# A change to a kernel

A Trainium2 kernel in raw Bass. Each change is traced through the code before it is run; then its result is given, and at the end why.

## The inputs

From the reference program:

~~~python
D_MODEL = 1024
BATCH = 1
SEQ = 1024
DEPTH = 1
D_MIX = D_MODEL
D_CONV = D_MIX // 2
CONV_GROUPS = 8
D_GLA = D_MIX - D_CONV
GLA_HEADS = 4
HEAD_V = D_GLA // GLA_HEADS
HEAD_K = HEAD_V // 2
D_GLA_K = GLA_HEADS * HEAD_K
GATE_RANK = 16
GATE_NORMALIZER = 16.0
CHUNK = 64
D_FF = 2816
CONV_WIDTH = 3
EPS = 1e-6
SPLIT_SIZES = (D_CONV, D_CONV, D_CONV,
               D_GLA_K, D_GLA_K, D_GLA, D_GLA,
               GATE_RANK, GATE_RANK)
D_IN = sum(SPLIT_SIZES)
N_MIXERS = 2
RMS_EPS = 1e-6
MLA_HEADS = 8
QK_NOPE_DIM = 128
QK_ROPE_DIM = 64
V_HEAD_DIM = 128
Q_LORA_RANK = 384
KV_LORA_RANK = 256
ROPE_THETA = 10000.0
Q_BLOCK = 128
MLA_WIDTH = MLA_HEADS * V_HEAD_DIM
MLA_QK_DIM = QK_NOPE_DIM + QK_ROPE_DIM
MLA_IN_WIDTH = Q_LORA_RANK + KV_LORA_RANK + QK_ROPE_DIM + MLA_WIDTH
HYENA_WIDTH = D_MODEL
HYENA_ORDER = 2
SHORT_CONV = 3
POS_EMB_DIM = 33
POS_BANDS = (POS_EMB_DIM - 1) // 2
FILTER_HIDDEN = 64
N_DIRS = 2
DECAY_TARGET = 1e-2
FAST_DECAY_PCT = 0.3
def setup_inputs(seed=0):
    out = dict(first_inputs(seed))
    for name, value in second_inputs(seed + 1).items():
        if name != "x":
            out[name + "_2"] = value
    return out
def setup_inputs(seed=0):
    import zlib
    import numpy as np
    out = dict(_drawn_inputs(seed))
    spreads = {}
    factors = {'gate_bias_fwd': 4.613,
     'gate_bias_bwd': 4.299,
     'l0_norm_2': 8.0,
     'l0_q_norm_2': 8.0,
     'l0_kv_norm_2': 8.0,
     'final_norm_2': 5.9}
    for name, (base, spread) in spreads.items():
        noise = np.random.default_rng([zlib.crc32(name.encode()), seed]).standard_normal(out[name].shape)
        drawn = base * np.exp(spread * noise) if base else spread * noise
        out[name] = jnp.asarray(drawn.astype(out[name].dtype))
    for name, factor in factors.items():
        out[name] = (out[name] * factor).astype(out[name].dtype)
    return out
~~~

## The kernel

This version passes the check below. Parts that the changes do not touch are left out, as marked.

~~~python
from contextlib import ExitStack
import concourse.bass as bass
from concourse import mybir
ACT = mybir.ActivationFunctionType
ALU = mybir.AluOpType
AX = mybir.AxisListType
F32 = mybir.dt.float32
F32R = mybir.dt.float32r
U8 = mybir.dt.uint8
P = 128
T = 1024
HT = 512
D = 1024
KT = D // P
# ... lines 15 to 18 left out
CH = 64
NCH = T // CH
DMA = 16
EPS = 1e-6
MH = 8
ROPE = 64
QR, KVR = 384, 256
QT, KVT = QR // P, KVR // P
CT = QT + KVT
SOFT = (P + ROPE) ** -0.5
RING = 3
# ... lines 30 to 32 left out
U_FF = 33
U_LOOP = U_FF + 4
U_L0 = 99
U_ATT = 113
U_LAST = 125
NU = 133
C_PRE, C_POST, C_FPRE, C_FPOST, C_L0, C_FIN = (KT * n for n in range(6))
# ... lines 40 to 42 left out
C_CA = C_BIAS + HEADS
C_CF = C_CA + 12
C_LOW = C_CF + 6 * FT
NC = C_LOW + 1
def block_kernel(nc, xT, w_units, cols, w_gate, cos_t, sin_t, ident_t, mask_t, outT):
    ctx = ExitStack()
    with ctx:
        def sem(name):
            return ctx.enter_context(nc.semaphore(name))
        def sb(name, shape, dt=F32):
            return ctx.enter_context(nc.sbuf_tensor(name, shape, dt))
        def over(*tensors):
            with ExitStack() as s:
                return [s.enter_context(nc.sbuf_tensor(*t)) for t in tensors]
        mix = nc.dram_tensor("mix", (12 * P, T), F32, kind="Internal").ap()
        resid1 = nc.dram_tensor("resid1", (KT, P, T), F32, kind="Internal").ap()
        resid2 = nc.dram_tensor("resid2", (KT, P, T), F32, kind="Internal").ap()
        gates = nc.dram_tensor("gates", (MH, P, T), F32, kind="Internal").ap()
        heads = nc.dram_tensor("heads", (MH, P, T), F32, kind="Internal").ap()
        col = sb("col", [P, NC])
        idn = sb("idn", [P, P])
        ones = sb("ones", [P, P])
# ... lines 65 to 69 left out
        rstd = sb("rstd", [P, T])
        root = sb("root", [P, T])
        sq = sb("sq", [P, 2, T])
        stat = sb("stat", [P, 4, 4])
        xin, = over(("xin", [P, KT, T], F32))
        spill, sgo, gc, gb, conv, prod = over(
            ("spill", [P, 3, T], F32), ("sgo", [P, T], F32), ("gc", [P, T], F32), ("gb", [P, T], F32),
            ("conv", [P, T], F32), ("prod", [P, T + 2], F32))
        qd, kd, vt, _s, scf, scb, ty, qk1 = over(
            ("qd", [P, T], F32), ("kd", [P, T], F32), ("vt", [P, T], F32), ("pad1", [P, T], F32),
            ("scf", [P, HT], F32), ("scb", [P, HT], F32), ("ty", [P, T], F32), ("qk1", [P, 2, T], F32))
        yo, = over(("yo", [P, KT, T], F32))
        ch, gspill = over(("ch", [P, CT, T], F32R), ("gspill", [P, 3, T], F32))
        _c, qnh, qnl, qps = over(("pad2", [P, CT, T], F32), ("qnh", [P, 2, HT], F32R),
                                 ("qnl", [P, 2, HT], F32R), ("qps", [P, 2, HT], F32R))
        sb("region1", [P, 8 * T + 8])
        hh, hl = over(("hh", [P, KT, T], F32R), ("hl", [P, KT, T], F32R))
        ybh, ybl, qk0, ko, kot, vv, spv1 = over(
            ("ybh", [P, 4, T], F32R), ("ybl", [P, 4, T], F32R), ("qk0", [P, 2, T], F32), ("ko", [P, T], F32),
            ("kot", [P, T], F32), ("vv", [P, 2, T], F32), ("spv1", [P, NCH, P], F32))
# ... lines 90 to 96 stand in the diff
            ("m01", [P, T], F32), ("lr", [32, T], F32), ("wg", [32, HEADS, P], F32))
        _y, _z, spv0, sc0, dec = over(
            ("pad3", [P, 8, T], F32), ("pad4", [P, HEADS, T], F32), ("spv0", [P, NCH, P], F32),
            ("sc0", [P, T], F32), ("dec", [P, 2, NCH], F32))
        _w, xr = over(("pad5", [P, 12, T], F32), ("xr", [P, 2, T], F32))
        ah, al, cc, uu = over(("ah", [P, 4, T], F32R), ("al", [P, 4, T], F32R), ("cc", [P, 2, T], F32),
                              ("uu", [P, 2, T + 2], F32))
        kph, kpl, cost, sint, cl, cq, acc = over(
            ("kph", [P, T], F32R), ("kpl", [P, T], F32R), ("cost", [P, T], F32), ("sint", [P, T], F32),
            ("cl", [P, CT, T], F32R), ("cq", [P, CT, T], F32), ("acc", [P, T], F32))
        _a, _b, knh, knl, rope, qhi = over(
            ("pad6", [P, 4, T], F32), ("pad7", [P, CT, T], F32), ("knh", [P, 2, T], F32R),
            ("knl", [P, 2, T], F32R), ("rope", [P, 2, HT], F32), ("qhi", [P, HT], F32R))
        sb("region3", [P, 15 * T + 8])
        psum = ctx.enter_context(nc.psum_tensor("psum", [P, 8, HT], F32))
        def bank(n):
# ... lines 113 to 125 stand in the diff
        root_ready, rstd_ready, evac = sem("root_ready"), sem("rstd_ready"), sem("evac")
        go_silu, spilled = sem("go_silu"), [sem(f"spilled{j}") for j in range(3)]
        gate_done, gate_fn, la_ready, cum_ready = sem("gate_done"), sem("gate_fn"), sem("la_ready"), sem("cum_ready")
        prod_ready, conv_mid, conv_sum = sem("prod_ready"), sem("conv_mid"), sem("conv_sum")
        ya_hi, ya_lo = sem("ya_hi"), sem("ya_lo")
        q_in, k_in, v_in, g_in = sem("q_in"), sem("k_in"), sem("v_in"), sem("g_in")
        exp_qk, to_last, exp_last, prep_done = sem("exp_qk"), sem("to_last"), sem("exp_last"), sem("prep_done")
        kout_ready = sem("kout_ready")
        kt_done, vt_done, kot_ready, vv_ready = sem("kt_done"), sem("vt_done"), sem("kot_ready"), sem("vv_ready")
        kv_done, state_step, sc_done, sc_masked = sem("kv_done"), sem("state_step"), sem("sc_done"), sem("sc_masked")
        sc_ready, o_done, osq_ready, osum_done = sem("sc_ready"), sem("o_done"), sem("osq_ready"), sem("osum_done")
        oroot, o_norm, yb_hi, yb_lo = sem("oroot"), sem("o_norm"), sem("yb_hi"), sem("yb_lo")
        acc_step, sum_done = sem("acc_step"), sem("sum_done")
        xr_in, res_scaled, res_ready, res_out = [sem("xr_in0"), sem("xr_in1")], sem("res_scaled"), sem("res_ready"), sem("res_out")
        yo_zero, up_evac, tap_sum = sem("yo_zero"), sem("up_evac"), sem("tap_sum")
        act_silu, a_mul, a_hi, a_lo = sem("act_silu"), sem("a_mul"), sem("a_hi"), sem("a_lo")
        down_done, down_evac = sem("down_done"), sem("down_evac")
        rope_in, rope_part, kp_sum, kp_hi, kp_lo = sem("rope_in"), sem("rope_part"), sem("kp_sum"), sem("kp_hi"), sem("kp_lo")
        csq_ready, cacc_step, csum_done, c_root, c_rstd = sem("csq_ready"), sem("cacc_step"), sem("csum_done"), sem("c_root"), sem("c_rstd")
        c_norm, c_hi, c_lo = sem("c_norm"), sem("c_hi"), sem("c_lo")
        gate_silu, gate_out = sem("gate_silu"), [sem(f"gate_out{j}") for j in range(3)]
        piece_done, piece_hi, piece_out = sem("piece_done"), sem("piece_hi"), sem("piece_out")
        qp_part, qp_sum, qp_hi, qp_lo = sem("qp_part"), sem("qp_sum"), sem("qp_hi"), sem("qp_lo")
        s_done, s_max, s_bias, s_exp = sem("s_done"), sem("s_max"), sem("s_bias"), sem("s_exp")
        s_inv, p_ready, t_done, pt_hi, pt_lo = sem("s_inv"), sem("p_ready"), sem("t_done"), sem("pt_hi"), sem("pt_lo")
# ... lines 151 to 156 stand in the diff
            if not isinstance(v, int) or v > 0:
                eng.wait_ge(s, v)
        PIECES = (
            ((1, 0, "N1", 6), (2, 0, "R1", 7), (2, 1, "V0", 7), (3, 0, "V1", 6), (3, 1, "K0", 7), (4, 0, "V2", 6),
# ... lines 161 to 163 left out
        PAIR = len(PIECES[0]) + len(PIECES[1])
        def pieces(pair, par, step, place, last):
            base, found = pair * PAIR + (len(AHEAD) + len(PIECES[0]) * par), []
            for j, (at, where, kind, bk) in enumerate(PIECES[par]):
                if (at, where) == (step, place) and not (last and par and kind in AHEAD):
# ... lines 169 to 171 left out
        def out_of_6(pair, par, step):
            last = max(j for j, p in enumerate(PIECES[par]) if p[0] <= step and p[3] == 6)
            return pair * PAIR + (len(AHEAD) + len(PIECES[0]) * par) + last + 1
        @block.sync
        def _(sync):
            def load(u, s, reuse):
                if reuse is not None:
                    sync.wait_ge(w_split, reuse)
                sync.dma_start(wstage[:, s], w_units[u]).then_inc(w_loaded[s], DMA)
            for u in range(STG):
                load(u, u, None)
            main = (NU - STG) // STG
            with sync.Fori(0, main) as i:
                for j in range(STG):
# ... lines 186 to 191 stand in the diff
            pool.memset(epsc[:, :], EPS).then_inc(ones_set, 1)
            pool.memset(m01[:, :], 1.0).then_inc(m01_set, 1)
            pool.wait_ge(m01_set, 1)
            chunks = m01[:, :].rearrange("p (n c) -> p n c", c=CH)
# ... lines 196 to 199 left out
            def split(u, s, slot_, loaded, used):
                pool.wait_ge(w_loaded[s], loaded)
                if used is not None:
                    pool.wait_ge(unit_done, used)
                pool.tensor_tensor(wh[:, slot_], wstage[:, s], ones[:, :].unsqueeze(1).to_broadcast([P, 8, P]),
                                   ALU.mult).then_inc(w_high, 1)
                pool.wait_ge(w_high, u + 1)
                pool.tensor_tensor(wl[:, slot_], wstage[:, s], wh[:, slot_].bitcast(F32),
                                   ALU.subtract).then_inc(w_split, 1)
            for u in range(6):
                split(u, u % STG, u % RING, DMA * (u // STG + 1), u - RING + 1 if u >= RING else None)
            main = NU // 6
            with pool.Fori(1, main) as i:
                for j in range(6):
                    split(i * 6 + j, j % STG, j % RING, i * (3 * DMA) + DMA * (j // STG + 1),
# ... lines 215 to 220 stand in the diff
            def products(out, wslot, b, x, xk, start, stop):
                for n, (w, part) in enumerate(SPLIT):
                    for half in range(2):
                        t = slice(half * HT, half * HT + HT)
                        mm = pe.matmul(out[:, t], w[:, wslot, b, :], x[part][:, xk, t],
                                       start=start and n == 0, stop=stop and n == 2)
                return mm
            def unit(out, wslot, x):
# ... lines 229 to 240 stand in the diff
                for half in range(2):
                    t = slice(half * HT, half * HT + HT)
                    mm = pe.matmul(out[:, t], ones[:, :], x[:, t], start=start, stop=stop)
                return mm
# ... lines 245 to 251 stand in the diff
                    if isinstance(i, int):
                        if j == 2:
                            pe.wait_ge(evac, 1)
                    else:
                        pe.wait_ge(evac, i * 3 + (j - 1))
                    unit(slot((1 + j) % 3), (1 + j) % 3, H)
# ... lines 258 to 264 stand in the diff
                    t = slice(half * HT, half * HT + HT)
                    mm = pe.matmul(slot((13 + g) % 3)[:, t], wg[:, g, :], lr[:, t], start=True, stop=True)
                mm.then_inc(gate_done, 1)
            with pe.Fori(0, 4) as j:
                for r in range(3):
                    pe.wait_ge(w_split, j * 3 + (U_CONV + r + 1))
                    pe.wait_ge(evac, j * 3 + (15 + r))
                    unit(slot((17 + r) % 3), (U_CONV + r) % RING, H)
            def gla_scores(h):
# ... lines 274 to 277 left out
                else:
                    pe.wait_ge(evac, 29)
# ... lines 280 to 306 left out
            def gla_output(h):
# ... lines 308 to 322 left out
                sums(slot(0), sq[:, 0, :]).then_inc(osum_done, 1)
# ... lines 324 to 329 left out
            def out_unit(m, wslot, pslot):
                pe.wait_ge(w_split, m + (U_OUT + 1))
                if not isinstance(m, int):
                    pe.wait_ge(evac, m + 27)
                for k, (x, xk) in enumerate(Y):
# ... lines 335 to 339 left out
                    mm = products(slot(pslot), wslot, k, x, xk, k == 0, k == KT - 1)
                mm.then_inc(unit_done, 1)
            out_unit(0, U_OUT % RING, 1)
            out_unit(1, (U_OUT + 1) % RING, 2)
            with pe.Fori(0, 2) as i:
                for r in range(3):
# ... lines 346 to 359 stand in the diff
                pe.wait_ge(a_lo, groups * 2 + 2)
                for m in range(KT):
                    if not isinstance(groups, int) or groups or m >= 2:
                        pe.wait_ge(down_evac, groups * KT + (m - 1))
                    for kk in range(2):
                        mm = products(slot(2 + m % 2), (wslot + kk) % RING, m, (ah, al), 2 * buf + kk,
# ... lines 366 to 368 left out
                    else:
                        mm.then_inc(unit_done, 2)
            def ff_group(i, d, first):
                base = i * 12 + (U_LOOP + 6 * d)
                for j in range(4):
                    pe.wait_ge(w_split, base + (j + 1))
                    pe.wait_ge(up_evac, i * 8 + (4 * (1 + d) + j - 1))
                    unit(slot(j % 2), (U_LOOP + j) % RING, H)
                if first:
                    pe.wait_ge(root_ready, 3)
                down(base + 4, d % 2, i * 2 + d)
            ff_group(0, 0, True)
            ff_group(0, 1, False)
            with pe.Fori(1, 5) as i:
                ff_group(i, 0, False)
                ff_group(i, 1, False)
# ... lines 385 to 395 stand in the diff
                unit(slot(j % 3), j % RING, H)
            def gate_unit(m, r):
                pe.wait_ge(w_split, m + (U_L0 + 7))
                pe.wait_ge(evac, m + 41)
                unit(slot(r), r, H)
            pe.wait_ge(root_ready, 5)
            for m in range(2):
                gate_unit(m, m)
            for n in range(2):
                pe.wait_ge(cacc_step, (QT, CT)[n])
                if n:
                    pe.wait_ge(c_root, 1)
                sums(slot(3), acc[:, :]).then_inc(csum_done, 1)
# ... lines 409 to 411 left out
            pe.wait_ge(evac, 51)
            pe.wait_ge(c_lo, CT)
# ... lines 414 to 421 left out
            def piece(number, kind, bk, out_before, pair, par):
                ahead = kind in AHEAD
                u = U_ATT + (1 if kind[0] == "V" else (2, 3)[par] if ahead else 2 * par)
                pe.wait_ge(w_split, pair * 3 + (u + 1))
                wait(pe, piece_out, out_before)
                if bk == 6:
                    wait(pe, og_ready, pair * 4 + (2 * par - (1 if kind == "N1" else 0)))
                half = int(kind[1])
# ... lines 430 to 443 left out
                mm.then_inc(piece_done, 1)
            def scores(pair, par, n):
                c = pair * 16 + (8 * par + n)
                g, q = n // 4, slice(n % 4 * P, n % 4 * P + P)
                wait(pe, s_exp, c - 1)
                if n % 4 == 0:
                    wait(pe, piece_out, pair * PAIR + (len(AHEAD) + len(PIECES[0]) * par + 2 * g))
                    pe.wait_ge(qp_lo, pair * 4 + (2 * par + g + 1))
                for half in range(2):
                    t = slice(half * HT, half * HT + HT)
                    for m, (a, b) in enumerate(((qnh, knh[:, par]), (qnh, knl[:, par]), (qnl, knh[:, par]),
                                                (qps, kph), (qps, kpl))):
                        mm = pe.matmul(slot(n % 2)[:, t], a[:, g, q], b[:, t], start=m == 0, stop=m == 4)
                        if (half, m) == (0, 0) and (n == 3 or (n == 6 and par == 0)):
                            mm.then_inc(unit_done, 1)
                mm.then_inc(s_done, 1)
# ... lines 460 to 466 left out
            def weigh(pair, par, g, out_before):
                pe.wait_ge(pt_lo, pair * 16 + (8 * par + 4 * g + 4))
                pe.wait_ge(piece_out, out_before)
                wait(pe, og_ready, pair * 4 + (2 * par + g))
# ... lines 471 to 476 left out
            def head_pair(pair, first, last):
                for par in range(2):
                    for n in range(8):
                        scores(pair, par, n)
                        before = (pair, 0) if par else (pair - 1, 1)
                        for todo_piece in pieces(pair, par, n, 0, last):
# ... lines 483 to 485 left out
                        if n == 6:
                            weigh(pair, par, 0, out_of_6(pair, par, 6 if not (last and par) else 2))
# ... lines 488 to 491 left out
                        for todo_piece in pieces(pair, par, n, 1, last):
                            piece(*todo_piece, pair, par)
            for number, kind in enumerate(AHEAD):
                piece(number, kind, 7, number, -1, 1)
            head_pair(0, True, False)
# ... lines 497 to 519 stand in the diff
            act.dma_start(idn[:, :], ident_t).then_inc(const_in, DMA)
            act.dma_start(rstd[:, 0:2 * P], mask_t).then_inc(const_in, DMA)
            def high_and_square(src, gain, n, k):
                act.activation(hh[:, k, :], src, ACT.Copy, scale=col[:, gain + k:gain + k + 1]).then_inc(h_hi, 1)
                if n * KT + k >= 2:
                    act.wait_ge(sq_used, n * KT + k - 1)
# ... lines 526 to 532 stand in the diff
            act.wait_ge(sq_used, KT)
            act.wait_ge(ones_set, 1)
            take_root(root[:, :], slot(3), D, None, root_ready)
            def spills(i):
                for j in range(3):
                    act.wait_ge(evac, i * 3 + (j + 2))
# ... lines 539 to 544 left out
            act.wait_ge(rstd_ready, 1)
            for g in range(HEADS):
                z = sq[:, g % 2, :]
                act.wait_ge(evac, 14 + g)
                if g:
                    act.wait_ge(la_ready, g)
                act.activation(root[:, :], z, ACT.Abs).then_inc(gate_fn, 1)
                act.wait_ge(gate_fn, 3 * g + 1)
                act.activation(root[:, :], root[:, :], ACT.Exp, scale=-1.0).then_inc(gate_fn, 1)
                act.wait_ge(gate_fn, 3 * g + 2)
                act.activation(root[:, :], root[:, :], ACT.Ln, bias=1.0).then_inc(gate_fn, 1)
# ... lines 556 to 570 left out
            with act.Fori(0, 4) as j:
                act.wait_ge(prod_ready, j + 1)
                act.activation(conv[:, :], prod[:, 1:T + 1], ACT.Copy,
                               scale=col[:, bass.ds(j * 3 + (C_CA + 1), 1)]).then_inc(conv_mid, 1)
                act.wait_ge(conv_sum, j * 3 + 3)
                act.activation(yah[:, j, :], conv[:, :], ACT.Copy).then_inc(ya_hi, 1)
            def decay_k(h):
                act.wait_ge(cum_ready, 2 * h + 2)
                last = cum[:, h, :].rearrange("p (n c) -> p n c", c=CH)
# ... lines 580 to 582 left out
                act.activation(ko[:, :], ko[:, :], ACT.Exp, scale=1 / 16).then_inc(exp_last, 1)
            def decay_q(h):
                e1, e2 = ((qk0, qk1)[h % 2][:, n, :] for n in range(2))
                if h < 2:
                    act.wait_ge(unit_done, U_OUT)
                act.activation(e1, cum[:, h, :], ACT.Exp, scale=1 / 16)
                act.activation(e2, cum[:, h, :], ACT.Exp, scale=-1 / 16).then_inc(exp_qk, 1)
            def turned_kv(h):
# ... lines 591 to 593 left out
                act.activation(kot[:, :], slot(1), ACT.Copy).then_inc(kot_ready, 1)
# ... lines 595 to 598 left out
                act.activation(vv[:, h % 2, :], slot(1), ACT.Copy).then_inc(vv_ready, 1)
# ... lines 600 to 665 left out
            for k in range(2):
                act.dma_start(xr[:, k, :], resid1[k]).then_inc(xr_in[k], DMA)
            for m in range(KT):
# ... lines 669 to 671 left out
                act.activation(sq[:, m % 2, :], yo[:, m, :], ACT.Square).then_inc(fsq_ready, 1)
            act.wait_ge(sum_done, 2)
# ... lines 674 to 678 left out
            act.activation(kph[:, :], root[:, :], ACT.Copy).then_inc(kp_hi, 1)
            for n in range(CT):
                act.wait_ge(evac, 39 + n)
                if n >= 2:
                    act.wait_ge(cacc_step, n - 1)
                act.activation(sq[:, n % 2, :], cq[:, n, :], ACT.Square).then_inc(csq_ready, 1)
            def gate_tile(m, r):
                act.wait_ge(evac, m + 44)
# ... lines 687 to 689 left out
            for n in range(2):
# ... lines 691 to 695 left out
                for k in (range(QT), range(QT, CT))[n]:
# ... lines 697 to 699 left out
                    act.activation(ch[:, k, :], cq[:, k, :], ACT.Copy).then_inc(c_hi, 1)
# ... lines 701 to 704 left out
            def piece(number, kind, bk, out_before, pair, par):
                if kind[0] == "R":
                    g = int(kind[1])
                    act.wait_ge(qp_sum, pair * 4 + (2 * par + g + (3 if kind in AHEAD else 1)))
                    act.activation(qhi[:, :], rope[:, 0, :], ACT.Copy).then_inc(qp_hi, 1)
                    return
                act.wait_ge(piece_done, number + 1)
                half = int(kind[1])
# ... lines 713 to 718 left out
                act.activation(out, bank(bk), ACT.Copy).then_inc(piece_hi, 1)
            def normalise(pair, par, n):
                c = pair * 16 + (8 * par + n)
                act.wait_ge(s_inv, c + 1)
                act.activation(pp[:, n % 4, :], pp[:, n % 4, :], ACT.Copy,
                               scale=stat[:, n % 4, 3:4]).then_inc(p_ready, 1)
            def exponents(pair, par, n):
# ... lines 726 to 728 left out
                act.activation(pp[:, n % 4, :], slot(n % 2), ACT.Exp, bias=stat[:, n % 4, 1:2], scale=SOFT,
                               accum_out=stat[:, n % 4, 2:3]).then_inc(s_exp, 1)
            def turned(pair, par, n):
                act.wait_ge(t_done, pair * 16 + (8 * par + n + 1))
                q = slice(n % 4 * P, n % 4 * P + P)
                act.activation(pth[:, :, q], slot(2).rearrange("p (k q) -> p k q", k=TT),
                               ACT.Copy).then_inc(pt_hi, 1)
            def fetch_gate(pair, par, g):
# ... lines 737 to 742 stand in the diff
                   .then_inc(head_out[g], DMA)
            def head_pair(pair, first, last):
                for par in range(2):
                    before = (pair, 0) if par else (pair - 1, 1)
                    for n in range(8):
# ... lines 748 to 752 left out
                        for todo_piece in pieces(pair, par, n, 0, last):
# ... lines 754 to 758 left out
                        for todo_piece in pieces(pair, par, n, 1, last):
                            piece(*todo_piece, pair, par)
                        if n == 3:
                            if not (first and par == 0):
# ... lines 763 to 770 stand in the diff
            with act.Fori(1, 3) as pair:
# ... lines 772 to 805 stand in the diff
            f32 = lambda ap: ap.bitcast(F32)
            def inverse(n):
                dve.wait_ge(root_ready, n)
                dve.reciprocal(rstd[:, :], root[:, :]).then_inc(rstd_ready, 1)
                dve.wait_ge(rstd_ready, n)
            def low_of(src, gain, n, k):
                dve.wait_ge(h_hi, n * KT + k + 1)
                dve.scalar_tensor_tensor(hl[:, k, :], src, col[:, gain + k:gain + k + 1], f32(hh[:, k, :]),
                                         ALU.mult, ALU.subtract).then_inc(h_lo, 1)
            def scaled(out, src, signal):
# ... lines 816 to 822 stand in the diff
            dve.wait_ge(mask_set, 4)
            inverse(1)
            dve.wait_ge(unit_done, 1)
            scaled(lr[:, :], slot(0)[0:32, :], evac)
            dve.memset(prod[:, 0:1], 0.0)
            dve.memset(prod[:, T + 1:T + 2], 0.0).then_inc(pad_set, 1)
            def spills(i):
                for j in range(3):
                    dve.wait_ge(unit_done, i * 3 + (j + 2))
                    if not isinstance(i, int):
                        dve.wait_ge(spilled[j], i * DMA)
                    scaled(spill[:, j, :], slot((1 + j) % 3), evac)
# ... lines 835 to 838 left out
            for g in range(HEADS):
                z = sq[:, g % 2, :]
                dve.wait_ge(gate_done, g + 1)
                dve.tensor_scalar(z, slot((13 + g) % 3), col[:, C_BIAS + g:C_BIAS + g + 1], None,
                                  ALU.add).then_inc(evac, 1)
                dve.wait_ge(gate_fn, 3 * g + 3)
                dve.scalar_tensor_tensor(z, z, 0.0, root[:, :], ALU.min, ALU.subtract).then_inc(la_ready, 1)
                dve.wait_ge(la_ready, g + 1)
                dve.tensor_tensor_scan(cum[0:CH, g, :], m01[0:CH, :], z[0:CH, :], 0.0, ALU.mult,
                                       ALU.add).then_inc(cum_ready, 1)
                dve.tensor_tensor_scan(cum[CH:P, g, ::-1], m01[CH:P, ::-1], z[CH:P, ::-1], 0.0, ALU.mult,
                                       ALU.add).then_inc(cum_ready, 1)
            dve.wait_ge(pad_set, 1)
            with dve.Fori(0, 4) as j:
                tap = lambda n: col[:, bass.ds(j * 3 + (C_CA + n), 1)]
                dve.wait_ge(unit_done, j * 3 + (U_CONV + 1))
                scaled(gc[:, :], slot(2), evac)
                dve.wait_ge(unit_done, j * 3 + (U_CONV + 2))
                scaled(prod[:, 1:T + 1], slot(0), evac)
                dve.wait_ge(evac, j * 3 + 19)
                dve.tensor_tensor(prod[:, 1:T + 1], prod[:, 1:T + 1], gc[:, :], ALU.mult).then_inc(prod_ready, 1)
                dve.wait_ge(prod_ready, j + 1)
                dve.wait_ge(conv_mid, j + 1)
                dve.scalar_tensor_tensor(conv[:, :], prod[:, 0:T], tap(0), conv[:, :], ALU.mult,
                                         ALU.add).then_inc(conv_sum, 1)
                dve.wait_ge(conv_sum, j * 3 + 1)
                dve.scalar_tensor_tensor(conv[:, :], prod[:, 2:T + 2], tap(2), conv[:, :], ALU.mult,
                                         ALU.add).then_inc(conv_sum, 1)
                dve.wait_ge(unit_done, j * 3 + (U_CONV + 3))
                scaled(gb[:, :], slot(1), evac)
                dve.wait_ge(evac, j * 3 + 20)
                dve.wait_ge(conv_sum, j * 3 + 2)
                dve.tensor_tensor(conv[:, :], conv[:, :], gb[:, :], ALU.mult).then_inc(conv_sum, 1)
# ... lines 872 to 875 left out
            dve.wait_ge(unit_done, U_OUT)
# ... lines 877 to 881 left out
            def prepare_k(h):
# ... lines 883 to 892 left out
                dve.tensor_tensor(ko[:, :], kd[:, :], ko[:, :], ALU.mult).then_inc(kout_ready, 1)
# ... lines 894 to 948 left out
            def add_squares(out, src, m, signal, count):
                if m == 0:
                    dve.tensor_copy(out, src).then_inc(signal, 1)
                else:
                    dve.wait_ge(signal, count)
                    dve.tensor_tensor(out, out, src, ALU.add).then_inc(signal, 1)
# ... lines 955 to 1057 left out
            for n in range(2):
# ... lines 1059 to 1062 left out
                for k in (range(QT), range(QT, CT))[n]:
                    dve.scalar_tensor_tensor(cq[:, k, :], cq[:, k, :], col[:, C_CN + k:C_CN + k + 1],
                                             root[:, :], ALU.mult, ALU.mult).then_inc(c_norm, 1)
                    dve.wait_ge(c_hi, k + 1)
                    dve.tensor_tensor(cl[:, k, :], cq[:, k, :], f32(ch[:, k, :]), ALU.subtract).then_inc(c_lo, 1)
            for m in range(2, KT):
                gate_tile(m)
            def low(dst, src, high_, count, wait, signal):
                dve.wait_ge(wait, count)
                dve.tensor_tensor(dst, src, f32(high_), ALU.subtract).then_inc(signal, 1)
            def piece(number, kind, bk, out_before, pair, par):
                half = int(kind[1])
                if kind[0] == "R":
                    t = slice(half * HT, half * HT + HT)
                    c = pair * 4 + (2 * par + half + (3 if kind in AHEAD else 1))
                    dve.wait_ge(piece_done, number + 1)
# ... lines 1079 to 1082 left out
                    dve.scalar_tensor_tensor(qps[:, half, :], f32(qhi[:, :]), col[:, C_LOW:C_LOW + 1],
                                             rope[:, 0, :], ALU.mult, ALU.add).then_inc(qp_lo, 1)
                    return
                if kind[0] == "K":
                    part = slice(half * HT, half * HT + HT)
# ... lines 1088 to 1099 left out
            def maxima(pair, par, n):
                c = pair * 16 + (8 * par + n)
                dve.wait_ge(s_done, c + 1)
                dve.reduce_max(stat[:, n % 4, 0:1], slot(n % 2), AX.X).then_inc(s_max, 1)
                dve.wait_ge(s_max, c + 1)
                dve.tensor_scalar(stat[:, n % 4, 1:2], stat[:, n % 4, 0:1], -SOFT, None,
                                  ALU.mult).then_inc(s_bias, 1)
            def inverse_sum(pair, par, n):
                c = pair * 16 + (8 * par + n)
                dve.wait_ge(s_exp, c + 1)
                dve.reciprocal(stat[:, n % 4, 3:4], stat[:, n % 4, 2:3]).then_inc(s_inv, 1)
# ... lines 1111 to 1114 left out
            def gated(pair, par, g):
                dve.wait_ge(pv_done, pair * 4 + (2 * par + g + 1))
                dve.wait_ge(gate_in[g], pair * (2 * DMA) + DMA * (par + 1))
                wait(dve, head_out[g], pair * (2 * DMA) + DMA * par)
                t = slice(g * HT, g * HT + HT)
                dve.tensor_tensor(root[:, t], bank(6), rstd[:, t], ALU.mult).then_inc(og_ready, 1)
            def head_pair(pair, first, last):
                for par in range(2):
                    before = (pair, 0) if par else (pair - 1, 1)
                    for n in range(8):
                        maxima(pair, par, n)
                        for todo_piece in pieces(pair, par, n, 0, last):
                            piece(*todo_piece, pair, par)
                        if n == 2 and not (first and par == 0):
                            gated(*before, 1)
                        if n == 6:
                            gated(pair, par, 0)
                        if n >= 2:
                            turned(pair, par, n - 2)
                        elif not (first and par == 0):
                            turned(*before, n + 6)
# ... lines 1136 to 1141 stand in the diff
            with dve.Fori(1, 3) as pair:
# ... lines 1143 to 1164 stand in the diff
    def blocks(parts):
        return np.stack(parts, 1)
    r = lambda a, b: np.arange(a, b)
    w = inputs["w_in"][0]
    gbc, gcc, gvc, q, k, v, go, lr = 0, 512, 1024, 1536, 1792, 2048, 2560, 3072
    ranks = np.zeros((D, P), w.dtype)
# ... lines 1171 to 1249 left out
    out = nc.dram_tensor("outT", (KT, P, T), F32, kind="ExternalOutput").ap()
    block_kernel(nc, outT=out, **args)
# ... lines 1252 to 1254 left out
~~~

## The check

Each version is built for the chip and then run in the instruction-level simulator with its race detector on. The run must end, and the outputs must be finite and agree with the reference within bounds. A version can fail by a data race, a semaphore race, a deadlock, NaN or inf, wrong values, a read of memory that it has not written, or a refusal by the build. The simulator fills memory that was never written with NaN and refuses most reads of bytes that still belong to an earlier tile. The race detector takes semaphore waits and drains, with what follows from them, as order. Queue order serves between TensorE's matmuls and transposes, except in the row-tile case below; on another engine it does not order a compute instruction's write after an earlier compute instruction's read, whatever the distance. It also counts as data races, when nothing orders them, two engines on one PSUM bank and 32-partition quadrant, reads included; two matmuls from different row tiles of one tiling mode into one bank and quadrant; and two Pool instructions in which different Q7 cores both read or both write the same 16 partitions, the cores being counted from each operand's start partition. A wait on an engine's compute instruction covers its earlier compute instructions. Most reads of SBUF or PSUM bytes last written under another tensor's name are refused, padding included.

## Change 1, to the kernel above

~~~diff
--- before.py
+++ after.py
@@ -90,7 +90,7 @@
         pth, ptl, vh, vl, pp = over(
             ("pth", [P, TT, HT], F32R), ("ptl", [P, TT, HT], F32R), ("vh", [P, TT, 2 * P], F32R),
             ("vl", [P, TT, 2 * P], F32R), ("pp", [P, 4, T], F32))
-        oh, ol = over(("oh", [P, KT, T], F32R), ("ol", [P, KT, T], F32R))
+        y3, res = over(("y3", [P, KT, T], F32), ("res", [P, KT, T], F32))
         sb("region2", [P, 16 * T])
         yah, yal, cum, m01, lr, wg = over(
             ("yah", [P, 4, T], F32R), ("yal", [P, 4, T], F32R), ("cum", [P, HEADS, T], F32),
@@ -113,13 +113,19 @@
             return psum[:, n, :]
         def slot(n):
             return psum[:, 2 * n:2 * n + 2, :].rearrange("p a b -> p (a b)")
+        def head_parts(k):
+            if k < CT:
+                return ch[:, k, :], cl[:, k, :]
+            if k < CT + 2:
+                return knh[:, k - CT, :], knl[:, k - CT, :]
+            return kph[:, :], kpl[:, :]
         def chunk_kv(c):
             q = c // 2
             return bank(4 + 2 * (c % 2) + q // 4)[:, q % 4 * P:q % 4 * P + P]
         w_loaded = [sem(f"w_loaded{i}") for i in range(STG)]
         w_high, w_split = sem("w_high"), sem("w_split")
         unit_done = sem("unit_done")
-        const_in, x_in = sem("const_in"), [sem(f"x_in{k}") for k in range(KT)]
+        col_in, const_in, x_in = sem("col_in"), sem("const_in"), [sem(f"x_in{k}") for k in range(KT)]
         ones_set, m01_set, pad_set = sem("ones_set"), sem("m01_set"), sem("pad_set")
         mask_set = sem("mask_set")
         h_hi, h_lo, sq_ready, sq_used = sem("h_hi"), sem("h_lo"), sem("sq_ready"), sem("sq_used")
@@ -151,6 +157,8 @@
         pv_done, og_ready = sem("pv_done"), sem("og_ready")
         gate_in, head_out = [sem(f"gate_in{g}") for g in range(2)], [sem(f"head_out{g}") for g in range(2)]
         o_in, oh_ready, ol_ready = [sem("o_in0"), sem("o_in1")], sem("oh_ready"), sem("ol_ready")
+        res_in, half_done, y_scaled = [sem(f"res_in{m}") for m in range(KT)], sem("half_done"), sem("y_scaled")
+        fin_half, out_half = sem("fin_half"), sem("out_half")
         fsq_ready, facc_step, fin_ready, out_done = sem("fsq_ready"), sem("facc_step"), sem("fin_ready"), sem("out_done")
         block = ctx.enter_context(nc.Block())
         def wait(eng, s, v):
@@ -186,6 +194,10 @@
                     load(i * STG + STG + j, j, i * STG + 1 + j)
             for u in range(STG + main * STG, NU):
                 load(u, u % STG, u - STG + 1)
+            for k in range(KT):
+                sync.wait_ge(fin_half, k + 1)
+                sync.dma_start(outT[k, :, 0:HT], y3[:, k, 0:HT]).then_inc(out_half, DMA)
+            sync.wait_ge(out_half, KT * DMA)
         @block.gpsimd
         def _(pool):
             pool.memset(ones[:, :], 1.0)
@@ -215,6 +227,10 @@
                           i * 6 + (j - RING + 1))
             for u in range(6 * main, NU):
                 split(u, u % STG, u % RING, DMA * (u // STG + 1), u - RING + 1)
+            pool.wait_ge(rstd_ready, 6)
+            for k in range(KT):
+                pool.wait_ge(y_scaled, k + 1)
+                pool.tensor_tensor(y3[:, k, 0:HT], y3[:, k, 0:HT], rstd[:, 0:HT], ALU.mult).then_inc(fin_half, 1)
         @block.tensor
         def _(pe):
             SPLIT = ((wh, 0), (wh, 1), (wl, 0))
@@ -229,12 +245,13 @@
                 for k in range(KT):
                     mm = products(out, wslot, k, x, k, k == 0, k == KT - 1)
                 mm.then_inc(unit_done, 1)
-            def first_unit(wslot, n):
+            def first_units(wslots, n):
                 for k in range(KT):
                     pe.wait_ge(h_lo, n * KT + k + 1)
-                    mm = products(slot(0), wslot, k, (hh, hl), k, k == 0, k == KT - 1)
-                    if k == KT - 1:
-                        mm.then_inc(unit_done, 1)
+                    for j, wslot in enumerate(wslots):
+                        mm = products(slot(j), wslot, k, (hh, hl), k, k == 0, k == KT - 1)
+                        if k == KT - 1:
+                            mm.then_inc(unit_done, 1)
                     pe.wait_ge(sq_ready, n * KT + k + 1)
                     sums(slot(3), sq[:, k % 2, :], k == 0, k == KT - 1).then_inc(sq_used, 1)
             def sums(out, x, start=True, stop=True):
@@ -245,7 +262,7 @@
             H = (hh, hl)
             pe.wait_ge(ones_set, 1)
             pe.wait_ge(w_split, 1)
-            first_unit(0, 0)
+            first_units((0,), 0)
             def spilled_units(i):
                 for j in range(3):
                     pe.wait_ge(w_split, i * 3 + (j + 2))
@@ -258,7 +275,7 @@
             spilled_units(0)
             with pe.Fori(1, 4) as i:
                 spilled_units(i)
-            pe.wait_ge(const_in, 4 * DMA)
+            pe.wait_ge(const_in, 3 * DMA)
             for g in range(HEADS):
                 pe.wait_ge(evac, 11 + g)
                 for half in range(2):
@@ -346,14 +363,13 @@
                     out_unit(i * 3 + (2 + r), (U_OUT + 2 + r) % RING, r)
             pe.wait_ge(acc_step, 8)
             sums(slot(3), root[:, :]).then_inc(sum_done, 1)
-            pe.wait_ge(w_split, U_FF + 1)
+            pe.wait_ge(w_split, U_FF + 2)
             pe.wait_ge(evac, 37)
             pe.wait_ge(root_ready, 2)
-            first_unit(U_FF % RING, 1)
-            for j in range(1, 4):
+            first_units((U_FF % RING, (U_FF + 1) % RING), 1)
+            for j in range(2, 4):
                 pe.wait_ge(w_split, U_FF + j + 1)
-                if j >= 2:
-                    pe.wait_ge(up_evac, j - 1)
+                pe.wait_ge(up_evac, j - 1)
                 unit(slot(j % 2), (U_FF + j) % RING, H)
             def down(base, buf, groups, wslot=(U_LOOP + 4) % RING):
                 pe.wait_ge(w_split, base + 2)
@@ -385,11 +401,11 @@
             down(U_LOOP + 60, 0, 10, (U_LOOP + 60) % RING)
             pe.wait_ge(acc_step, 16)
             sums(slot(3), root[:, :]).then_inc(sum_done, 1)
-            pe.wait_ge(w_split, U_L0 + 1)
+            pe.wait_ge(w_split, U_L0 + 2)
             pe.wait_ge(up_evac, 44)
             pe.wait_ge(root_ready, 4)
-            first_unit(0, 2)
-            for j in range(1, 6):
+            first_units((0, 1), 2)
+            for j in range(2, 6):
                 pe.wait_ge(w_split, U_L0 + j + 1)
                 if j >= 3:
                     pe.wait_ge(evac, 37 + j - 2)
@@ -497,23 +513,58 @@
             with pe.Fori(1, 3) as pair:
                 head_pair(pair, False, False)
             head_pair(3, False, True)
+            def last_products(m, k, halves=(0, 1)):
+                for n in range(3):
+                    w, part = SPLIT[n]
+                    for half in halves:
+                        t = slice(half * HT, half * HT + HT)
+                        mm = pe.matmul(slot(m % 3)[:, t], w[:, (U_LAST + m) % RING, k, :], head_parts(k)[part][:, t],
+                                       start=k == 0 and n == 0, stop=k == KT - 1 and n == 2)
+                return mm
+            def first_heads(m, ks):
+                pe.wait_ge(w_split, U_LAST + m + 1)
+                for k in ks:
+                    pe.wait_ge(ol_ready, k + 1)
+                    mm = last_products(m, k)
+                if ks[-1] == KT - 1:
+                    mm.then_inc(unit_done, 1)
+            pe.wait_ge(s_exp, 8 * MH - 1)
+            first_heads(0, range(CT))
             turn(3, 1, 6)
+            pe.wait_ge(s_exp, 8 * MH)
+            first_heads(1, range(CT))
             turn(3, 1, 7)
+            first_heads(0, [CT])
+            first_heads(1, [CT])
             weigh(3, 1, 1, out_of_6(3, 1, 2))
-            for m in range(KT):
+            first_heads(0, [CT + 1])
+            first_heads(1, [CT + 1])
+            pe.wait_ge(ol_ready, KT + 1)
+            first_heads(0, [CT + 2])
+            first_heads(1, [CT + 2])
+            for m in range(2, KT - 1):
                 pe.wait_ge(w_split, U_LAST + m + 1)
                 if m >= 3:
                     pe.wait_ge(evac, 51 + m - 2)
                 for k in range(KT):
-                    if m == 0:
-                        pe.wait_ge(ol_ready, k + 1)
-                    mm = products(slot(m % 3), (U_LAST + m) % RING, k, (oh, ol), k, k == 0, k == KT - 1)
+                    mm = last_products(m, k)
                 mm.then_inc(unit_done, 1)
-            pe.wait_ge(facc_step, KT)
-            sums(slot(3), root[:, :]).then_inc(sum_done, 1)
+            pe.wait_ge(w_split, NU)
+            pe.wait_ge(evac, 51 + KT - 3)
+            def last_sum(half):
+                t = slice(half * HT, half * HT + HT)
+                pe.wait_ge(facc_step, KT + half)
+                pe.matmul(slot(3)[:, t], ones[:, :], root[:, t], start=True, stop=True).then_inc(sum_done, 1)
+            for half in range(2):
+                for k in range(KT):
+                    if half and k == KT - 2:
+                        last_sum(0)
+                    mm = last_products(KT - 1, k, (half,))
+                mm.then_inc(half_done, 1)
+            last_sum(1)
         @block.scalar
         def _(act):
-            act.dma_start(col[:, :], cols).then_inc(const_in, DMA)
+            act.dma_start(col[:, :], cols).then_inc(col_in, DMA)
             for k in range(KT):
                 act.dma_start(xin[:, k, :], xT[k]).then_inc(x_in[k], DMA)
             act.dma_start(wg[:, :, :], w_gate).then_inc(const_in, DMA)
@@ -526,7 +577,7 @@
                 act.activation(sq[:, k % 2, :], src, ACT.Square).then_inc(sq_ready, 1)
             def take_root(out, src, count, done, signal):
                 act.activation(out, src, ACT.Sqrt, bias=epsc[:, :], scale=1.0 / count).then_inc(signal, 1)
-            act.wait_ge(const_in, 4 * DMA)
+            act.wait_ge(col_in, DMA)
             for k in range(KT):
                 act.wait_ge(x_in[k], DMA)
                 high_and_square(xin[:, k, :], C_PRE, 0, k)
@@ -737,6 +788,16 @@
                 wait(act, og_ready, pair * 4 + (2 * par + g - 1))
                 act.dma_start(rstd[:, g * HT:g * HT + HT], gates[pair * 2 + par, :, g * HT:g * HT + HT])\
                    .then_inc(gate_in[g], DMA)
+            def load_head(k):
+                if k >= 2:
+                    act.wait_ge(ol_ready, k - 1)
+                if k == 6:
+                    for s in head_out:
+                        act.wait_ge(s, (MH - 1) * DMA)
+                act.dma_start(sq[:, k % 2, :], heads[k]).then_inc(o_in[k % 2], DMA)
+            def head_high(k):
+                act.wait_ge(o_in[k % 2], DMA * (k // 2 + 1))
+                act.activation(head_parts(k)[0], sq[:, k % 2, :], ACT.Copy).then_inc(oh_ready, 1)
             def store_head(pair, par, g):
                 act.wait_ge(og_ready, pair * 4 + (2 * par + g + 1))
                 act.dma_start(heads[pair * 2 + par, :, g * HT:g * HT + HT], root[:, g * HT:g * HT + HT])\
@@ -763,8 +824,20 @@
                                 store_head(*before, 1)
                             fetch_gate(pair, par, 0)
                         if n == 7:
-                            store_head(pair, par, 0)
+                            if not (last and par):
+                                store_head(pair, par, 0)
                             fetch_gate(pair, par, 1)
+                        if last and (par, n) == (0, 6):
+                            for s in head_out:
+                                act.wait_ge(s, (MH - 2) * DMA)
+                            load_head(0)
+                            load_head(1)
+                        if last and par and n >= 3:
+                            if n == 3:
+                                act.wait_ge(piece_done, 4 * PAIR)
+                            if n >= 4:
+                                load_head(n - 2)
+                            head_high(n - 3)
             for number, kind in enumerate(AHEAD):
                 piece(number, kind, 7, number, -1, 1)
             head_pair(0, True, False)
@@ -772,34 +845,38 @@
                 head_pair(pair, False, False)
             head_pair(3, False, True)
             normalise(3, 1, 7)
+            load_head(6)
             turned(3, 1, 6)
+            act.wait_ge(s_done, 8 * MH)
+            head_high(5)
             turned(3, 1, 7)
-            store_head(3, 1, 1)
-            for s in head_out:
-                act.wait_ge(s, MH * DMA)
-            for k in range(2):
-                act.dma_start(xr[:, k, :], resid2[k]).then_inc(xr_in[k], DMA)
-            for k in range(2):
-                act.dma_start(sq[:, k, :], heads[k]).then_inc(o_in[k], DMA)
+            head_high(6)
+            for g in range(2):
+                t = slice(g * HT, g * HT + HT)
+                act.wait_ge(og_ready, 2 * MH - 1 + g)
+                act.activation(head_parts(7)[0][:, t], root[:, t], ACT.Copy).then_inc(oh_ready, 1)
             act.wait_ge(pv_done, 2 * MH)
-            for k in range(KT):
-                act.wait_ge(o_in[k % 2], DMA * (k // 2 + 1))
-                act.activation(oh[:, k, :], sq[:, k % 2, :], ACT.Copy).then_inc(oh_ready, 1)
-                act.wait_ge(ol_ready, k + 1)
-                if k + 2 < KT:
-                    act.dma_start(sq[:, k % 2, :], heads[k + 2]).then_inc(o_in[k % 2], DMA)
             for m in range(KT):
+                act.dma_start(res[:, m, :], resid2[m]).then_inc(res_in[m], DMA)
+            for m in range(KT - 1):
                 act.wait_ge(evac, 52 + m)
-                if m + 2 < KT:
-                    act.dma_start(xr[:, m % 2, :], resid2[m + 2]).then_inc(xr_in[m % 2], DMA)
                 if m >= 2:
                     act.wait_ge(facc_step, m - 1)
-                act.activation(sq[:, m % 2, :], yo[:, m, :], ACT.Square).then_inc(fsq_ready, 1)
-            act.wait_ge(sum_done, 3)
-            take_root(root[:, :], slot(3), D, None, root_ready)
+                act.activation(sq[:, m % 2, :], y3[:, m, :], ACT.Square).then_inc(fsq_ready, 1)
+                act.activation(y3[:, m, :], y3[:, m, :], ACT.Copy,
+                               scale=col[:, C_FIN + m:C_FIN + m + 1]).then_inc(y_scaled, 1)
+            for half in range(2):
+                t = slice(half * HT, half * HT + HT)
+                act.wait_ge(evac, 51 + KT + half)
+                act.wait_ge(facc_step, KT - 2)
+                act.activation(sq[:, (KT - 1) % 2, t], y3[:, KT - 1, t], ACT.Square).then_inc(fsq_ready, 1)
+                act.activation(y3[:, KT - 1, t], y3[:, KT - 1, t], ACT.Copy,
+                               scale=col[:, C_FIN + KT - 1:C_FIN + KT]).then_inc(y_scaled, 1)
+                act.wait_ge(sum_done, 3 + half)
+                take_root(root[:, t], slot(3)[:, t], D, None, root_ready)
             for k in range(KT):
                 act.wait_ge(fin_ready, k + 1)
-                act.dma_start(outT[k], yo[:, k, :]).then_inc(out_done, DMA)
+                act.dma_start(outT[k, :, HT:T], y3[:, k, HT:T]).then_inc(out_done, DMA)
             act.wait_ge(out_done, KT * DMA)
         @block.vector
         def _(dve):
@@ -816,7 +893,7 @@
                 dve.tensor_tensor(out, src, rstd[0:out.shape[0], :], ALU.mult).then_inc(signal, 1)
             for k in range(KT):
                 low_of(xin[:, k, :], C_PRE, 0, k)
-            dve.wait_ge(const_in, 4 * DMA)
+            dve.wait_ge(const_in, 3 * DMA)
             for n in range(4):
                 dve.tensor_copy(mask[:, :, n * P:(n + 1) * P],
                                 rstd[:, 0:2 * P].rearrange("p (a b) -> p a b", a=2)).then_inc(mask_set, 1)
@@ -1136,6 +1213,10 @@
                         for todo_piece in pieces(pair, par, n, 1, last):
                             piece(*todo_piece, pair, par)
                         inverse_sum(pair, par, n)
+                        if last and par and n >= 3:
+                            head_low(n - 3)
+            def head_low(k):
+                low(head_parts(k)[1], sq[:, k % 2, :], head_parts(k)[0], k + 1, oh_ready, ol_ready)
             for number, kind in enumerate(AHEAD):
                 piece(number, kind, 7, number, -1, 1)
             head_pair(0, True, False)
@@ -1143,22 +1224,35 @@
                 head_pair(pair, False, False)
             head_pair(3, False, True)
             turned(3, 1, 6)
+            head_low(5)
             turned(3, 1, 7)
-            gated(3, 1, 1)
+            head_low(6)
+            for g in range(2):
+                if g:
+                    gated(3, 1, 1)
+                t = slice(g * HT, g * HT + HT)
+                low(head_parts(7)[1][:, t], root[:, t], head_parts(7)[0][:, t], MH + g, oh_ready, ol_ready)
+            for m in range(KT - 1):
+                dve.wait_ge(unit_done, U_LAST + m + 1)
+                dve.wait_ge(res_in[m], DMA)
+                dve.tensor_tensor(y3[:, m, :], slot(m % 3), res[:, m, :], ALU.add).then_inc(evac, 1)
+                dve.wait_ge(fsq_ready, KT + m + 1)
+                add_squares(root[:, :], sq[:, m % 2, :], m, facc_step, m)
+            dve.wait_ge(res_in[KT - 1], DMA)
+            for half in range(2):
+                t = slice(half * HT, half * HT + HT)
+                dve.wait_ge(half_done, half + 1)
+                dve.tensor_tensor(y3[:, KT - 1, t], slot((KT - 1) % 3)[:, t], res[:, KT - 1, t],
+                                  ALU.add).then_inc(evac, 1)
+                dve.wait_ge(fsq_ready, 2 * KT + half)
+                dve.wait_ge(facc_step, KT - 1)
+                dve.tensor_tensor(root[:, t], root[:, t], sq[:, (KT - 1) % 2, t], ALU.add).then_inc(facc_step, 1)
+                dve.wait_ge(root_ready, 6 + half)
+                dve.reciprocal(rstd[:, t], root[:, t]).then_inc(rstd_ready, 1)
+            dve.wait_ge(rstd_ready, 7)
             for k in range(KT):
-                low(ol[:, k, :], sq[:, k % 2, :], oh[:, k, :], k + 1, oh_ready, ol_ready)
-            for m in range(KT + 1):
-                if m < KT:
-                    dve.wait_ge(unit_done, U_LAST + m + 1)
-                    dve.wait_ge(xr_in[m % 2], DMA * (8 + m // 2 + 1))
-                    dve.tensor_tensor(yo[:, m, :], slot(m % 3), xr[:, m % 2, :], ALU.add).then_inc(evac, 1)
-                if m:
-                    dve.wait_ge(fsq_ready, KT + m)
-                    add_squares(root[:, :], sq[:, (m - 1) % 2, :], m - 1, facc_step, m - 1)
-            inverse(6)
-            for k in range(KT):
-                dve.scalar_tensor_tensor(yo[:, k, :], yo[:, k, :], col[:, C_FIN + k:C_FIN + k + 1], rstd[:, :],
-                                         ALU.mult, ALU.mult).then_inc(fin_ready, 1)
+                dve.wait_ge(y_scaled, k + 1 if k < KT - 1 else KT + 1)
+                dve.tensor_tensor(y3[:, k, HT:T], y3[:, k, HT:T], rstd[:, HT:T], ALU.mult).then_inc(fin_ready, 1)
 def _units(np, inputs):
     def up(w, cols):
         return w[:, cols].reshape(KT, P, P).transpose(1, 0, 2)
~~~

### Trace

1. The diff, hunk by hunk.
 - region2: `oh, ol` become F32 `y3, res`, 8T words each.
 - `head_parts` maps eight heads to `ch/cl`, `knh/knl`, `kph/kpl`. `col_in` splits off `const_in`. New semaphores are `res_in[m]`, `half_done`, `y_scaled`, `fin_half`, `out_half`.
 - sync stores columns 0:HT of `outT`. Pool multiplies `y3[:, k, 0:HT]` by `rstd[:, 0:HT]`.
 - PE: `first_units` runs one or two units. `const_in` waits drop to 3 * DMA. The tail interleaves `first_heads`, halves the last unit and the last sum.
 - ACT: `load_head`/`head_high` start in the last pair. The head 7 stores go. Residual loads all go into `res`. Square, scaling and root follow.
 - DVE: `head_low`, halves of head 7, new residual adds, halved reciprocal, final multiply of columns HT:T.

2. Region2 space and lifetime. `pth` and `ptl` are 8*512 = 4T each, so `y3` covers both. `vh` and `vl` are 2T each and `pp` is 4T, so `res` covers those. The total is 16T, as `sb("region2", [P, 16 * T])`. Is `res` loaded too early? `act.wait_ge(pv_done, 2 * MH)` precedes the loads, and the final `weigh` follows both final turns on PE. `y3` is first written after `unit_done` 126, which PE raises after that `weigh`. Both reuses close. Every `y3` and `res` byte is written under its own name before it is read.

3. Constants. The remaining `const_in` transfers are `wg`, `idn` and the mask: 48 = 3 * DMA. DVE's first use of `col` follows `h_hi`, and ACT raises that after `act.wait_ge(col_in, DMA)`. Closed.

4. `first_units`. For n=1, wslots 0 and 1 go to slots 0 and 1 (banks 0-3), and sums go to slot 3. `w_split, U_FF + 2` covers both weights; `evac` 37 covers the out units. At j=2, `up_evac` 1 frees slot 0. The `unit_done` marks stay in unit order. For n=2, `up_evac` 44 stands before, and j=3 onward waits on `evac`. No fault appears.

5. Heads loading. At pair 3, par 0, n=6, each `head_out` has received heads 0..5: 6*16 = 96 = (MH-2)*DMA, so the wait is met exactly. Loads 2..5 come at n=4..7 and wait `ol_ready` 1..4; load 6 waits 5. Thus each `sq` half has been read by the low subtraction two heads earlier, which follows `oh_ready` of the ACT copy. `load_head(6)` waits for 7*16 = 112; head 6's second half is stored at par 1, n=3. Closed.

6. Are key and latent buffers overwritten while in use? `head_high(0)` follows `piece_done` 4 * PAIR. The base 3*PAIR + AHEAD + PIECES[0], plus PIECES[1] less AHEAD, gives exactly 4*PAIR. The placement of those last pieces is in left-out lines; `out_of_6(3, 1, 2)` agrees with their ending by step 2. Writes to `knh` and `kph` follow `act.wait_ge(s_done, 8 * MH)`; the low halves follow `oh_ready`. Closed on the printed lines.

7. Tail deadlock? PE `first_heads(0, range(CT))` needs `ol_ready` 5, which DVE reaches at n=7 after `s_exp` 64; `scores(3,1,7)` has already been issued. Head 5 needs ACT `turned(6)` and DVE `turned(6)`; PE `turn(6)` is earlier. Head 7 needs `og_ready` 15 and 16; the second needs `weigh(3,1,1)`, also issued earlier. Weights 125, 126 and 127 need `unit_done` 123, 124 and 125, the last coming from par 1, n=3. No cycle.

8. PSUM. Slot 0 starts after `s_exp` 63 (c=62), slot 1 after 64. Each exponent follows DVE's maximum through `s_bias`. Slot 2 for m=2 follows `pt_lo` 64. At m=3 `evac` 52 frees slot 0; at m=7 `evac` 56 frees slot 1. In the last unit, half 0 is bank 2 and half 1 bank 3, so DVE's read of the first does not meet PE's writes to the second. Likewise the last sums use banks 6 and 7. Closed.

9. The final loop on ACT, for m=0:
 `act.wait_ge(evac, 52 + m)`
 `act.activation(sq[:, m % 2, :], y3[:, m, :], ACT.Square).then_inc(fsq_ready, 1)`
 `act.activation(y3[:, m, :], y3[:, m, :], ACT.Copy, scale=...).then_inc(y_scaled, 1)`
 The Square reads 1024 columns of `y3[:, 0]`; the next ACT instruction writes those same columns. Is the write ordered after the Square's read? Between the two there is no wait on `fsq_ready` and no drain. The check says that queue order on an engine other than TensorE does not order a write after an earlier read. The Trainium skill's ScalarE and PSUM pages give ACT a strict FIFO queue, but that is issue order and gives no completion signal. The Copy's own in-place read does not help the Square's.

10. Could another engine's wait supply the order? The last waits before the Copy are `evac` 52+m and, for m>=2, `facc_step` m-1; both come before the Square of m. DVE's `fsq_ready` wait holds DVE only. At m=0, 3 and 6 the picture is identical, and in both halves of m=7 the Square on `y3[:, 7, t]` is again followed directly by a Copy onto it. Elsewhere ACT puts explicit waits between dependent steps, as in `act.wait_ge(gate_fn, 3 * g + 1)`, and DVE scaled `yo` in the old tail only after the root chain. The pair here is unordered.

11. Remaining counts. `y_scaled` reaches 7 after m=6, 8 after half 0, 9 after half 1; Pool's k=7 needs 8 and DVE's needs 9. `rstd_ready` goes 5 to 6 to 7, `root_ready` likewise; `sum_done` is 3 then 4, `facc_step` 8 then 9, `evac` 59 then 60. Pool and DVE write disjoint column halves of `y3`, and Pool's operands are all SBUF. The stores follow `fin_half` and `fin_ready`. These close.

12. Weighing. Buffer reuse, counts and banks hold on the printed lines. The one fault is ACT's write to `y3` just after its own Square's read of the same bytes, with nothing that counts as order; it arises for every tile on every schedule, first at m=0. In-order values would probably be right, so the forecast is a report by the race detector and not wrong numbers.

Verdict before the run: it fails with a data race (chance of passing: 9 in 100).

### Result

The version passed the check.

## Why change 1 passed

A near version deadlocked:

~~~text
DeadlockException: Deadlock detected!
simulate(): machine quiescent with 11 timeline(s) still parked — deadlock:
  Core 0: DVE waits for ACT, ACT waits for DVE.
  The program has branches, so an instruction said to be still to come may never run.
  Core 0: DVE is stuck at I-9352 (Reciprocal, kernel.py:1249): root_ready (Sem123) is 5 and must be >= 6. ACT I-7319 (Activation, kernel.py:576) would add 1, but comes 3 instructions after I-7316, where ACT is stuck; 1 more instruction would add to it.
[cut]
~~~

From that version to this one (the hunks that bear on the fault; one other is left out):

~~~diff
--- before.py
+++ after.py
@@ -856,21 +859,20 @@
             for m in range(KT):
                 act.dma_start(res[:, m, :], resid2[m]).then_inc(res_in[m], DMA)
-            for m in range(KT + 1):
-                half = m - (KT - 1)
-                t = slice(half * HT, half * HT + HT) if half >= 0 else slice(0, T)
-                k = min(m, KT - 1)
+            for m in range(KT - 1):
                 act.wait_ge(evac, 52 + m)
                 if m >= 2:
-                    act.wait_ge(facc_step, m - 1 if half < 1 else KT - 2)
-                act.activation(sq[:, k % 2, t], y3[:, k, t], ACT.Square).then_inc(fsq_ready, 1)
-                if half < 0:
-                    act.activation(y3[:, k, :], y3[:, k, :], ACT.Copy,
-                                   scale=col[:, C_FIN + k:C_FIN + k + 1]).then_inc(y_scaled, 1)
+                    act.wait_ge(facc_step, m - 1)
+                act.activation(sq[:, m % 2, :], y3[:, m, :], ACT.Square).then_inc(fsq_ready, 1)
+                act.activation(y3[:, m, :], y3[:, m, :], ACT.Copy,
+                               scale=col[:, C_FIN + m:C_FIN + m + 1]).then_inc(y_scaled, 1)
             for half in range(2):
                 t = slice(half * HT, half * HT + HT)
+                act.wait_ge(evac, 51 + KT + half)
+                act.wait_ge(facc_step, KT - 2)
+                act.activation(sq[:, (KT - 1) % 2, t], y3[:, KT - 1, t], ACT.Square).then_inc(fsq_ready, 1)
+                act.activation(y3[:, KT - 1, t], y3[:, KT - 1, t], ACT.Copy,
+                               scale=col[:, C_FIN + KT - 1:C_FIN + KT]).then_inc(y_scaled, 1)
                 act.wait_ge(sum_done, 3 + half)
                 take_root(root[:, t], slot(3)[:, t], D, None, root_ready)
-                act.activation(y3[:, KT - 1, t], y3[:, KT - 1, t], ACT.Copy,
-                               scale=col[:, C_FIN + KT - 1:C_FIN + KT]).then_inc(y_scaled, 1)
             for k in range(KT):
                 act.wait_ge(fin_ready, k + 1)
~~~

The tail could most easily have broken in the ACT–DVE exchange for the last tile. DVE's half loop adds half 0 (`evac` 59), accumulates its square, then runs `dve.wait_ge(root_ready, 6 + half)` before half 1's add can raise `evac` to 60. So ACT must take half 0's root before it waits for 60.

The near version ran its squares to m = 8, with `act.wait_ge(evac, 52 + m)` = 60, before any `take_root`. The message shows DVE at the Reciprocal with `root_ready` 5, needing 6, and ACT stuck 3 instructions ahead of the Activation that would add 1. ACT's blocking wait is not named, but of the waits printed before that root only `evac` 60 is unmet: DVE has passed `facc_step` 8 and is parked ahead of the add that raises `evac` from 59.

Now one ACT loop does each half whole: `act.wait_ge(evac, 51 + KT + half)` gives 59, then Square, Copy, and `take_root` at `sum_done` 3; only the second trip asks for 60. On PE, `last_sum(0)` needs `facc_step` 8, which depends on `half_done` 1, already issued. The deciding rule, from the code, is that a wait must not stand ahead of the instruction its producer needs.

No race was reported for Square followed by the in-place Copy. No printed wait orders them, so the check's stated wording does not explain that; likely the detector does not count the earlier read once the Copy itself reads the same bytes.

The trace in hindsight. Steps 9, 10 and 12 went wrong as a forecast. They rightly found no wait between `ACT.Square` on `y3[:, m, :]` and the Copy onto it, but took the fault to arise "on every schedule" and put the chance of passing at 9 in 100. Step 9 also dismissed the Copy's own read of the same bytes without support, and it named the wrong page: the strict FIFO queue of ACT is stated on the PSUM and TensorE pages, not on the ScalarE page. The run gave no report, and the printed text alone does not settle why. For the chip, the Trainium skill gives ScalarE a strict FIFO queue; it states no completion rule for a write after a read, and no hardware run is shown.

Step 7 tested deadlock only for the heads and the last units' weights. Step 11 listed `root_ready`, `sum_done`, `facc_step` and `evac` as counts and never followed them as a chain. Following half 0 would have shown it: `evac` 59, `fsq_ready` 16, `facc_step` 8, `sum_done` 3, `root_ready` 6, and only then `evac` 60. The counts themselves were right.

To carry over. When a last tile is split in halves across engines, walk each half's semaphore chain in every engine's program order and check that no engine waits for half 1 before issuing what half 0's consumer needs.
